# A change to a kernel

A Trainium2 kernel in Tile. Each change is traced through the code before it is run; then its result is given, and at the end why.

## The inputs

From the reference program:

~~~python
D_MODEL = 1024
BATCH = 1
SEQ = 1024
DEPTH = 1
DEC_BATCH = 8
DEC_SEQ = 1
PAST_LEN = 256
PAGE_SIZE = 128
HEAD_DIM = 64
HPG = 4
GROUPS = ((128, 1), (512, 4), (2048, 16))
N_HEADS = len(GROUPS) * HPG
ATTN_W = N_HEADS * HEAD_DIM
ATTN_OUT_W = HPG * HEAD_DIM
D_CONV = D_MODEL
CONV_K = 31
D_FF = int(math.ceil(8 * D_MODEL / 3 / 256)) * 256
D_PLE = 256
N_BUCKETS = 32
MAX_DIST = 2048
BLK = 128
EPS = 1e-6
NEG = -1e30
SCALE = HEAD_DIM ** -0.5
IN_SPLITS = (ATTN_W, 2 * ATTN_W, 3 * ATTN_W, 3 * ATTN_W + 2 * D_CONV)
IN_W = 3 * ATTN_W + 2 * D_CONV + 2 * D_MODEL
kernel_name = 'hybrid_dilated_attn_conformer_conv_decoder_step'
_drawn_inputs = setup_inputs
def setup_inputs(seed: int = 0) -> dict:
    key = jax.random.key(seed)
    ks = jax.random.split(key, 32)
    f32 = jnp.float32
    def nrm(k, shape, scale):
        return scale * jax.random.normal(k, shape, f32)
    def gain(k, shape):
        return 1.0 + 0.05 * jax.random.normal(k, shape, f32)
    cl = [min(w, PAST_LEN) for (w, _) in GROUPS]
    return {
        'x_prompt': nrm(ks[0], (BATCH, SEQ, D_MODEL), 1.0),
        'x_sample': nrm(ks[1], (DEC_BATCH, DEC_SEQ, D_MODEL), 1.0),
        'p_prompt': nrm(ks[2], (DEPTH, BATCH, SEQ, D_PLE), 1.0),
        'p_sample': nrm(ks[3], (DEPTH, DEC_BATCH, DEC_SEQ, D_PLE), 1.0),
        'cache_kv_w128': nrm(ks[4], (DEPTH, DEC_BATCH, cl[0], 2, HPG, HEAD_DIM), 1.0),
        'cache_kv_w512': nrm(ks[5], (DEPTH, DEC_BATCH, cl[1], 2, HPG, HEAD_DIM), 1.0),
        'cache_kv_w2048': nrm(ks[6], (DEPTH, DEC_BATCH, cl[2], 2, HPG, HEAD_DIM), 1.0),
        'state_conv': nrm(ks[7], (DEPTH, DEC_BATCH, CONV_K - 1, D_CONV), 0.5),
        'rel_bias': nrm(ks[8], (N_BUCKETS, N_HEADS), 0.5),
        'norm_mix_pre': gain(ks[9], (DEPTH, D_MODEL)),
        'w_in': nrm(ks[10], (DEPTH, D_MODEL, IN_W), D_MODEL ** -0.5),
        'conv_w': nrm(ks[11], (DEPTH, CONV_K, D_CONV), CONV_K ** -0.5),
        'conv_b': nrm(ks[12], (DEPTH, D_CONV), 0.02),
        'conv_ln_g': gain(ks[13], (DEPTH, D_CONV)),
        'conv_ln_b': nrm(ks[14], (DEPTH, D_CONV), 0.02),
        'w_conv_out': nrm(ks[15], (DEPTH, D_CONV, D_MODEL), D_CONV ** -0.5),
        'w_attn_out': nrm(ks[16], (DEPTH, ATTN_OUT_W, D_MODEL), ATTN_OUT_W ** -0.5),
        'w_out': nrm(ks[17], (DEPTH, D_MODEL, D_MODEL), D_MODEL ** -0.5),
        'norm_mix_post': gain(ks[18], (DEPTH, D_MODEL)),
        'norm_ffn_pre': gain(ks[19], (DEPTH, D_MODEL)),
        'w_ffn_in': nrm(ks[20], (DEPTH, D_MODEL, 2 * D_FF), D_MODEL ** -0.5),
        'w_ffn_out': nrm(ks[21], (DEPTH, D_FF, D_MODEL), D_FF ** -0.5),
        'norm_ffn_post': gain(ks[22], (DEPTH, D_MODEL)),
        'ple_norm': gain(ks[23], (DEPTH, D_MODEL)),
        'w_ple_gate': nrm(ks[24], (DEPTH, D_MODEL, D_MODEL), D_MODEL ** -0.5),
        'w_ple_proj': nrm(ks[25], (DEPTH, D_PLE, D_MODEL), D_PLE ** -0.5),
    }
def setup_inputs(seed=0):
    import zlib
    import numpy as np
    out = dict(_drawn_inputs(seed))
    spreads = {}
    factors = {'conv_ln_b': 3.47, 'ple_norm': 23.245}
    for name, (base, spread) in spreads.items():
        noise = np.random.default_rng([zlib.crc32(name.encode()), seed]).standard_normal(out[name].shape)
        drawn = base * np.exp(spread * noise) if base else spread * noise
        out[name] = jnp.asarray(drawn.astype(out[name].dtype))
    for name, factor in factors.items():
        out[name] = (out[name] * factor).astype(out[name].dtype)
    return out
~~~

## The kernel

This version passes the check below. Parts that the changes do not touch are left out, as marked.

~~~python
from collections import deque
from contextlib import ExitStack
import numpy as np
import concourse.bass as bass
import concourse.tile as tile
from concourse import mybir
from concourse._compat import with_exitstack
from concourse.masks import make_identity
F32 = mybir.dt.float32
F32R = mybir.dt.float32r
AF = mybir.ActivationFunctionType
ALU = mybir.AluOpType
AX = mybir.AxisListType
P = 128
S = 1024
NS = 8
T = S + NS
D = 1024
KT = D // P
DFF = 2816
EPS = 1e-6
NEG = -1e30
GROUPS = ((128, 1), (512, 4), (2048, 16))
CH = ((0, 384), (384, 384), (768, 264))
CW = 384
SLOT = 1056
NSLOT = 42
NRAW = 3
LOW = 0
BUD = 2.6
CYCLES = [x for i in range(6) for x in (("t", i), ("u", i + 2))]
HID = (4, 4, 4, 4, 4, 2)
@with_exitstack
def decoder_step(ctx: ExitStack, tc: tile.TileContext, ins, outs):
    nc = tc.nc
    PSUM = bass.MemoryType.PSUM
    def pool(name, bufs, space=None):
        if space is None:
            return ctx.enter_context(tc.tile_pool(name=name, bufs=bufs))
        return ctx.enter_context(tc.tile_pool(name=name, bufs=bufs, space=space))
# ... lines 41 to 50 left out
    def nm(s):
        uid[0] += 1
        return f"{s}_{uid[0]}"
    def act(s, dt=F32):
        return actp.tile([P, SLOT], dt, tag="act", name=nm(s))
    def sc(s, shape=(P, 512)):
        return scp.tile(list(shape), F32, tag="sc", name=nm(s))
    def rl(s):
        return rlp.tile([P, CW], F32, tag="rl", name=nm(s))
    def bank():
        return psg.tile([P, 512], F32, tag="g", name=nm("g"))
    ALLM = ["m", "S0", "S1", "PT", "O"]
    mtags = deque(ALLM)
    def misc():
        nonlocal mtags
        mtags.rotate(-1)
        return psa.tile([P, 512], F32, tag=mtags[-1], name=nm("m"))
    V, A, G, TE, SY = nc.vector, nc.scalar, nc.gpsimd, nc.tensor, nc.sync
    caches = [ins["cache_kv_w128"][0], ins["cache_kv_w512"][0], ins["cache_kv_w2048"][0]]
    state = ins["state_conv"]
    xT_in, pT_in = ins["xT"], ins["pT"]
    w_in, w_conv_out, w_out = ins["w_in"], ins["w_conv_out"], ins["w_out"]
    w_ffn_in, w_ple_gate = ins["w_ffn_in"], ins["w_ple_gate"]
    w_attn_out, w_ffn_out, w_ple_proj = ins["w_attn_out"], ins["w_ffn_out"], ins["w_ple_proj"]
    yT, kTo, vTo = outs["yT"], outs["kT"], outs["vT"]
    kvs = outs["kvs"]
    cvp, cvs = outs["cvp"], outs["cvs"]
    def scratch(name, shape):
        return dram.tile(list(shape), F32, name=name)
    d_gA = scratch("d_gA", (KT, P, T))
    d_gB = scratch("d_gB", (KT, P, T))
    d_mA = scratch("d_mA", (KT, P, T))
    d_x1 = scratch("d_x1", (KT, P, T))
    d_o = scratch("d_o", (3, 2, P, S))
    d_bias = [scratch(f"d_bias{g}", (P, 4, 384)) for g in range(3)]
    d_qkv = scratch("d_qkv", (P, 3, 768))
    ident = const.tile([P, P], F32, name="ident")
    make_identity(nc, ident)
    ones1 = const.tile([P, 1], F32, name="ones1")
    V.memset(ones1, 1.0)
    onesD = const.tile([P, P], F32, name="onesD")
    V.memset(onesD, 1.0 / D)
    mhalf = const.tile([P, 4], F32, name="mhalf")
    V.memset(mhalf, -0.5)
    ysp = const.tile([P, KT, NS], F32, name="ysp")
    taps = const.tile([P, KT, 31], F32, name="taps")
    vecs = const.tile([P, 8, KT], F32, name="vecs")
    NMs = [const.tile([P, 32], F32, name=f"nm{g}") for g in range(3)]
    Ls = [const.tile([P, 32], F32, name=f"l{g}") for g in range(3)]
    osm = const.tile([P, 2, NS], F32, name="osm")
    cc = const.tile([P, 44], F32, name="cc")
    (V_MIXPRE, V_CONVB, V_LNG, V_LNB, V_MIXPOST, V_FFNPRE, V_FFNPOST, V_PLE) = range(8)
    wq = []
    wt = {}
    w_emitted = [0, 0]
    def w_cols(w, c0, nk=KT):
        wq.append((w[c0 // P], nk))
        return len(wq) - 1
    def w_rows(w, k):
        wq.append((w[k * P:(k + 1) * P, :].rearrange("p (f m) -> p f m", m=P), 8))
        return len(wq) - 1
    raws = {}
    def ensure(i):
        i = min(i, len(wq) - 1)
        while w_emitted[1] <= i:
            while w_emitted[0] < min(w_emitted[1] + NRAW, len(wq)):
                j = w_emitted[0]
                src, n = wq[j]
                r = rawp.tile([P, 8 * P], F32, tag="raw", name=nm("raw"))
                SY.dma_start(r[:, :n * P].rearrange("p (k m) -> p k m", m=P), src)
                raws[j] = r
                w_emitted[0] += 1
            j = w_emitted[1]
            r, n = raws.pop(j), wq[j][1]
            hi, lo = act("wh", F32R), act("wl", F32R)
            A.activation(hi[:, :n * P], r[:, :n * P], AF.Copy)
            V.tensor_sub(lo[:, :n * P], r[:, :n * P], hi[:, :n * P].bitcast(F32))
            wt[j] = tuple(x[:, :n * P].rearrange("p (k m) -> p k m", m=P) for x in (hi, lo))
            w_emitted[1] += 1
    def W(i):
        return wt[i]
    bg = deque()
    def pump(us):
        tc.cur_priority += LOW
        while us > 0 and bg:
            try:
                us -= next(bg[0]) or 1.0
            except StopIteration:
                bg.popleft()
        tc.cur_priority -= LOW
    chains = []
    def tick():
        for ch in list(chains):
            ch[1] -= 1
            if ch[1] <= 0:
                try:
                    ch[1] = next(ch[0])
                except StopIteration:
                    chains.remove(ch)
    def drain_bg():
        pump(10 ** 9)
    def mm3(ps, n, hi_w, lo_w, xh, xl, first, last):
        TE.matmul(ps, hi_w, xh, start=first, stop=False)
        TE.matmul(ps, hi_w, xl, start=False, stop=False)
        TE.matmul(ps, lo_w, xh, start=False, stop=last)
    def gemm_bank(wi, xs, c, nk=KT):
        t0, n = CH[c]
        ps = bank()
        sp = W(wi)
        for k in range(nk):
            xh, xl = xs[k]
            mm3(ps[:, :n], n, sp[0][:, k], sp[1][:, k],
                xh[:, t0:t0 + n], xl[:, t0:t0 + n], k == 0, k == nk - 1)
        return ps
    def gemm_bank_rows(wis, f, xs, c):
        t0, n = CH[c]
        ps = bank()
        nk = len(wis)
        for k in range(nk):
            xh, xl = xs[k]
            sp = W(wis[k])
            mm3(ps[:, :n], n, sp[0][:, f], sp[1][:, f],
                xh[:, t0:t0 + n], xl[:, t0:t0 + n], k == 0, k == nk - 1)
        return ps
    def split_to(src, hi, lo, c):
        t0, n = CH[c]
        A.activation(hi[:, t0:t0 + n], src, AF.Copy)
        V.tensor_sub(lo[:, t0:t0 + n], src, hi[:, t0:t0 + n].bitcast(F32))
    def tok_blocks(c):
        n = CH[c][1]
        return [(b, b * P, min(P, n - b * P)) for b in range((n + P - 1) // P)]
    def token_rstd(acc, c):
        ps = misc()
        for b, o, n in tok_blocks(c):
            TE.transpose(ps[:n, o:o + P], acc[:, o:o + n], ident)
        cs = colp.tile([P, 3], F32, tag="col", name=nm("cs"))
        pv = ps[:, :CW].rearrange("p (b f) -> p b f", f=P)
        if c == 2:
            V.memset(cs, 1.0)
            V.tensor_reduce(cs[:, :2], pv[:, :2], axis=AX.X, op=ALU.add)
            V.tensor_reduce(cs[:NS, 2:3], pv[:NS, 2:3], axis=AX.X, op=ALU.add)
        else:
            V.tensor_reduce(cs, pv, axis=AX.X, op=ALU.add)
        r0 = colp.tile([P, 3], F32, tag="col", name=nm("r0"))
        V.tensor_scalar(r0, cs, 1.0 / D, EPS, op0=ALU.mult, op1=ALU.add)
        r1 = colp.tile([P, 3], F32, tag="col", name=nm("r1"))
        G.tensor_tensor(r1, r0, mhalf[:, :3], op=ALU.pow)
        return r1
    def bcast_cols(r1, c):
        rb = misc()
        for b, o, n in tok_blocks(c):
            TE.matmul(rb[:, o:o + n], r1[:n, b:b + 1].to_broadcast([n, P]), ident[:n, :n],
                      start=True, stop=True)
        return rb
    class SumSq:
        def __init__(self, c, slot=False):
            self.n, self.acc = CH[c][1], [None, None]
            self.pair = act("acc") if slot else None
        def add(self, f, src):
            n, e = self.n, f % 2
            if self.acc[e] is None:
                self.acc[e] = rl("acc") if self.pair is None else self.pair[:, e * CW:(e + 1) * CW]
                A.activation(self.acc[e][:, :n], src, AF.Square)
                return
            sq = sc("sq")
            A.activation(sq[:, :n], src, AF.Square)
            (G if e else V).tensor_add(self.acc[e][:, :n], self.acc[e][:, :n], sq[:, :n])
        def total(self):
            n = self.n
            V.tensor_add(self.acc[0][:, :n], self.acc[0][:, :n], self.acc[1][:, :n])
            return self.acc[0]
    def split_alt(src, hi, lo, c, f):
        t0, n = CH[c]
        A.activation(hi[:, t0:t0 + n], src, AF.Copy)
        (G if f % 2 else V).tensor_sub(lo[:, t0:t0 + n], src, hi[:, t0:t0 + n].bitcast(F32))
    def split_scaled(src, g, hi, lo, c):
        t0, n = CH[c]
        A.activation(hi[:, t0:t0 + n], src, AF.Identity, scale=g)
        V.scalar_tensor_tensor(lo[:, t0:t0 + n], src, g, hi[:, t0:t0 + n].bitcast(F32),
                               op0=ALU.mult, op1=ALU.subtract)
    def chunk_slots(name):
        sl = [act(name) for _ in range(4)]
        return sl, [sl[f // 2][:, f % 2 * CW:(f % 2 + 1) * CW] for f in range(KT)]
    def load_chunk(sl, src, c):
        t0, n = CH[c]
        for i, s in enumerate(sl):
            SY.dma_start(s[:, :2 * CW].rearrange("p (f t) -> p f t", t=CW)[:, :, :n],
                         src[2 * i:2 * i + 2, :, t0:t0 + n].rearrange("f p t -> p f t"))
    U0 = 2304
    wi_gate, wi_a, wi_qkv = {}, {}, {}
    triples = [(g, hp) for g in range(3) for hp in range(2)]
    for i in range(2):
        wi_gate[i] = w_cols(w_in, U0 + D + i * P)
        wi_a[i] = w_cols(w_in, U0 + i * P)
    for kind, i in CYCLES:
        if kind == "u":
            wi_gate[i] = w_cols(w_in, U0 + D + i * P)
            wi_a[i] = w_cols(w_in, U0 + i * P)
        else:
            g, hp = triples[i]
# ... lines 251 to 259 left out
    for G_ in HID:
        gu = []
        for j in range(0, G_, 2):
            gu.append([(w_cols(w_ffn_in, (h0 + j + e) * P), w_cols(w_ffn_in, DFF + (h0 + j + e) * P))
                       for e in range(2)])
        wi_ff.append((gu, [w_rows(w_ffn_out, h0 + j) for j in range(G_)]))
        h0 += G_
    wi_pp = [w_rows(w_ple_proj, k) for k in range(2)]
    wi_P = [w_cols(w_ple_gate, i * P) for i in range(KT)]
    xin = {}
    def vec(v, f):
        return vecs[:, v, f:f + 1]
    def load_x(c):
        xin[c] = chunk_slots("xin")
        load_chunk(xin[c][0], xT_in, c)
    load_x(0)
    SY.dma_start(vecs, ins["vecs"])
    ensure(1)
    load_x(1)
    ensure(3)
    load_x(2)
    SY.dma_start(cc, ins["cc"])
    SY.dma_start(taps, ins["taps"])
    hs = [(act("hh", F32R), act("hl", F32R)) for _ in range(KT)]
    def first_norm(c):
        n = CH[c][1]
        xs = xin[c][1]
        sq = SumSq(c)
        for f in range(KT):
            sq.add(f, xs[f][:, :n])
        yield 1
        r1 = token_rstd(sq.total(), c)
        yield 1
        rb = bcast_cols(r1, c)
        for f in range(KT):
            hf = sc("hf")
            V.scalar_tensor_tensor(hf[:, :n], xs[f][:, :n], vec(V_MIXPRE, f), rb[:, :n],
                                   op0=ALU.mult, op1=ALU.mult)
            split_alt(hf[:, :n], hs[f][0], hs[f][1], c, f)
            if f % 4 == 3:
                yield 1
    for _ in first_norm(0):
        pass
    def setup():
        strow = [act("strow") for _ in range(2)]
        for i in range(2):
            SY.dma_start(strow[i][:120, :D], state[i * 4:(i + 1) * 4].rearrange("b t c -> (b t) c"))
        for cp in range(4):
            ps = misc()
            for e in range(2):
                for i in range(2):
                    ct = cp * 2 + e
                    TE.transpose(ps[:, (e * 2 + i) * 120:(e * 2 + i + 1) * 120],
                                 strow[i][:120, ct * P:(ct + 1) * P], ident[:120, :120])
            pr = sc("stp")
            for e in range(2):
                ct = cp * 2 + e
# ... lines 317 to 319 left out
            V.tensor_reduce(ysp[:, cp * 2:cp * 2 + 2, :],
                            pr[:, :480].rearrange("p (c b t) -> p c b t", c=2, t=30),
                            axis=AX.X, op=ALU.add)
            for e in range(2):
                ct = cp * 2 + e
                V.tensor_scalar(ysp[:, ct], ysp[:, ct], vec(V_CONVB, ct), None, op0=ALU.add)
            yield
        tab = colp.tile([33, 12], F32, tag="tab", name="tab", bufs=1)
        V.memset(tab, 1.0)
        SY.dma_start(tab[:32], ins["rel_bias"])
        for g in range(3):
            oh = sc("oh", (32, 130))
            SY.dma_start(oh, ins["oh"][:, g])
            for h in range(4):
                ps = misc()
                TE.matmul(ps[:, :130], tab[:32, g * 4 + h:g * 4 + h + 1].to_broadcast([32, P]), oh,
                          start=True, stop=True)
                r = sc("brow", (P, 384))
                G.memset(r, NEG)
# ... lines 339 to 371 left out
    sbias = const.tile([P, 64], F32, name="sbias")
    ys = [None] * KT
    ysum = [None]
    def conv(ct, z, t38):
# ... lines 376 to 395 left out
        yield 1.3
    def pos_views(dst, src, g, t0, n):
        npr = min(n, S - t0)
        if g == 0:
# ... lines 400 to 412 left out
    def stat_col(g, blk, head):
        if g == 0:
            return blk * 4 + head
        if g == 1:
            return (blk % 2) * 16 + head * 4 + blk // 2
        return (blk // 4) * 16 + head * 4 + blk % 4
    def o_view(o, g, blk):
        if g == 0:
            return o[:, blk * P:(blk + 1) * P]
        if g == 1:
            r, half = blk // 2, blk % 2
            return o[:, :S].rearrange("p (l r) -> p r l", r=4)[:, r, half * P:(half + 1) * P]
        j, r = blk // 4, blk % 4
        return o[:, :S].rearrange("p (l j i r) -> p j r i l", j=2, i=2, r=4)[:, j, r]
    def attn_steps(g, hp, qT, kT, vtok, oT, release):
        for blk in range(8):
# ... lines 429 to 431 left out
            def qk(blk=blk, prev=prev, ko=ko, st=st):
                k0 = (blk - 1) * P if prev else blk * P
                nk = 256 - ko
                sp = [psa.tile([P, 512], F32, tag=f"S{h}", name=nm("S")) for h in range(2)]
# ... lines 436 to 452 left out
            def pt(prev=prev, st=st):
                ps = psa.tile([P, 512], F32, tag="PT", name=nm("PT"))
# ... lines 455 to 466 left out
            def pv(blk=blk, prev=prev, st=st):
                ps = psa.tile([P, 512], F32, tag="O", name=nm("O"))
# ... lines 469 to 483 left out
    def attn_slot():
        new = steps.popleft() if steps else None
        if len(flight) > 1 and flight[1] is not None:
            flight[1][2]()
        if len(flight) > 1:
            flight.pop()
        if new is not None:
            new[0]()
        if flight and flight[0] is not None:
            flight[0][1]()
        flight.appendleft(new)
    def attn_busy():
        return bool(steps) or any(f is not None for f in flight)
    def qkv_out(i, j, src, dstT):
        g, hp = triples[i]
        ps = misc()
# ... lines 500 to 510 left out
    def kv_prompt_out(g, hp, dst, srcT):
        d = dst[g][hp]
        if g == 0:
            SY.dma_start(d, srcT[:, S - P:S])
        elif g == 1:
            SY.dma_start(d.rearrange("p (r l) -> p r l", r=4),
                         srcT[:, :S].rearrange("p (r l) -> p r l", r=4)[:, :, P:])
        else:
            SY.dma_start(d, srcT[:, :S])
    def to_tok(srcT, name):
        tok = act(name)
        for b0 in range(0, 8, 4):
            ps = misc()
            for e in range(4):
                TE.transpose(ps[:, e * P:(e + 1) * P], srcT[:, (b0 + e) * P:(b0 + e + 1) * P], ident)
            A.activation(tok[:, b0 * P:(b0 + 4) * P], ps, AF.Copy)
        return tok
    held = {}
    def triple_bank(i, j, c):
        g, hp = triples[i]
        t0, n = CH[c]
        if c == 0:
            held[j] = act("qkv"[j] + "T")
        ps = gemm_bank(wi_qkv[i, j], hs, c)
        for dst, src in pos_views(held[j], ps, g, t0, n):
            A.activation(dst, src, AF.Copy, scale=0.125 if j == 0 else 1.0)
    def triple_done(i):
        g, hp = triples[i]
        qT, kT, vT = held[0], held[1], held[2]
        for j in range(3):
            qkv_out(i, j, None, held[j])
        vtok = to_tok(vT, "vtok")
        kv_prompt_out(g, hp, vTo, vT)
        kv_prompt_out(g, hp, kTo, kT)
        oT = act("oT")
        attn_steps(g, hp, qT, kT, vtok, oT, None)
    ohl = []
    def sample_attention():
        qkv = act("sq")
        SY.dma_start(qkv[:, :768], d_qkv[:, 0, :])
        score = colp.tile([P, 16, 4], F32, tag="score", name="score", bufs=1)
# ... lines 552 to 555 left out
        def load_kv(qi, t):
            kt = act("skv")
            kv = kt[:, :1024].rearrange("p (s f) -> p s f", s=4)
            if qi < 2:
                SY.dma_start(kv, c0[:, qi * 4:(qi + 1) * 4, t, :])
            elif qi == 2:
                SY.dma_start(kv, c1[:, :, 0, t, :])
            else:
                SY.dma_start(kv[:, 0], c2[:, 0, t, :])
                SY.dma_start(kt[:, 256:1024], d_qkv[:, 1 + t, :])
            return kt, kv
        def qv(g):
            return qkv[:, g * 256:(g + 1) * 256].rearrange("p (s f) -> p s f", s=1)
# ... lines 569 to 583 left out
        mx = colp.tile([P, 4], F32, tag="smx", name="smx", bufs=1)
        V.tensor_reduce(mx, score.rearrange("p s h -> p h s"), axis=AX.X, op=ALU.max)
        ps = misc()
        TE.transpose(ps[:4, :P], mx, ident)
        m4 = colp.tile([4, NS], F32, tag="m4", name="m4", bufs=1)
        V.tensor_reduce(m4, ps[:4, :P].rearrange("h (b k) -> h b k", k=16), axis=AX.X, op=ALU.max)
        m4x = colp.tile([4, NS, 16], F32, tag="m4x", name="m4x", bufs=1)
        V.tensor_copy(m4x, m4.rearrange("h (b o) -> h b o", o=1).to_broadcast([4, NS, 16]))
        ps = misc()
        TE.transpose(ps[:, :4], m4x.rearrange("h b k -> h (b k)"), ident[:4, :4])
        yield
        mb = colp.tile([P, 1, 4], F32, tag="mb", name="mb", bufs=1)
# ... lines 596 to 598 left out
        l4 = colp.tile([P, 4], F32, tag="l4", name="l4", bufs=1)
        V.tensor_reduce(l4, score.rearrange("p s h -> p h s"), axis=AX.X, op=ALU.add)
        yield
        acc = act("sacc")
# ... lines 603 to 615 left out
        ps = misc()
# ... lines 617 to 621 left out
        rd = colp.tile([P, 16], F32, tag="srd", name="srd", bufs=1)
# ... lines 623 to 625 left out
    def combine():
# ... lines 627 to 631 left out
        for which, src in ((0, NMs), (1, Ls)):
# ... lines 633 to 655 left out
            if which == 0:
                M = act("cM")
# ... lines 658 to 676 left out
        fh, fl = act("fh", F32R), act("fl", F32R)
        A.activation(fh[:16, :768], fv, AF.Copy)
        V.tensor_sub(fl[:16, :768], fv, fh[:16, :768].bitcast(F32))
        for hp in range(2):
            o3 = []
            for g in range(3):
                o = act("ogl")
                SY.dma_start(o[:, :S], d_o[g, hp])
                o3.append(o)
            ovs = [o[:, :S].rearrange("p (l r) -> p r l", r=4) for o in o3]
            for rp in range(2):
                for g in range(3):
                    ps = misc()
                    for e in range(2):
                        r1 = rp * 2 + e
                        for x in (fh, fl):
                            TE.matmul(ps[:, e * 256:(e + 1) * 256],
                                      sel[:16, (hp * 4 + r1) * P:(hp * 4 + r1 + 1) * P],
                                      x[:16, g * 256:(g + 1) * 256], start=x is fh, stop=x is fl)
                    v = ovs[g][:, rp * 2:rp * 2 + 2, :]
                    V.tensor_mul(v, v, ps.rearrange("p (r l) -> p r l", r=2))
# ... lines 698 to 700 left out
            V.tensor_copy(o3[0][:, S:T], osm[:, hp])
            hi, lo = act("oh", F32R), act("ol", F32R)
            A.activation(hi[:, :T], o3[0][:, :T], AF.Copy)
            V.tensor_sub(lo[:, :T], o3[0][:, :T], hi[:, :T].bitcast(F32))
            ohl.append((hi, lo))
            yield
    mtags = deque(["m"])
    def u_banks(i, c, sig):
        t0, n = CH[c]
        ps = gemm_bank(wi_gate[i], hs, c)
        s = rl("sg")
        A.activation(s[:, :n], ps[:, :n], AF.Sigmoid)
        sig[i, c] = s
    def a_banks(i, c, sig, zs):
        t0, n = CH[c]
        if c == 0:
            z = act("z")
            G.memset(z[:, :30], 0.0)
            zs[i] = z, colp.tile([P, 38], F32, tag="t38", name=nm("t38"), bufs=4)
        z, t38 = zs[i]
        ps = gemm_bank(wi_a[i], hs, c)
        s = sig.pop((i, c))
        npr = min(n, S - t0)
        V.tensor_mul(z[:, 30 + t0:30 + t0 + npr], ps[:, :npr], s[:, :npr])
        if c < 2:
            return
        V.tensor_mul(t38, ps[:, 226:264], s[:, 226:264])
        ps = misc()
        TE.transpose(ps[:38, :P], t38, ident)
        r = sc("zrow", (38, P))
        A.activation(r, ps[:38, :P], AF.Copy)
        SY.dma_start(cvp[:, i * P:(i + 1) * P], r[:30, :])
        SY.dma_start(cvs[:, 29, i * P:(i + 1) * P], r[30:38, :])
        bg.append(conv(i, z, t38))
    def u_pair(i):
        sig, zs = {}, {}
        for c in range(3):
            ensure(wi_gate[i] + 1)
            u_banks(i, c, sig)
            pump(BUD)
        for c in range(3):
            ensure(wi_a[i] + 1)
            a_banks(i, c, sig, zs)
            attn_slot()
            pump(BUD)
    def first_pairs():
        sig, zs = {}, {}
        for c in range(3):
            if c < 2:
                chains.append([first_norm(c + 1), 0])
            for i in range(2):
                if c == 0 and i == 0:
                    ensure(wi_a[1])
                u_banks(i, c, sig)
                tick()
                if c == 2:
                    ensure(wi_a[1] + 1 + 2 * i)
                a_banks(i, c, sig, zs)
                tick()
                if c == 2:
                    ensure(wi_a[1] + 2 + 2 * i)
        while chains:
            tick()
        xin.clear()
    def triple(i):
        for j in range(3):
            for c in range(3):
                ensure(wi_qkv[i, j] + 1)
                triple_bank(i, j, c)
                attn_slot()
                pump(BUD)
        while attn_busy():
            attn_slot()
        triple_done(i)
        if i == 5:
            bg.append(sample_attention())
    first_pairs()
    bg.appendleft(setup())
    for kind, i in CYCLES:
        (u_pair if kind == "u" else triple)(i)
    while attn_busy():
        attn_slot()
    def layer_norm():
        for c in range(3):
            t0, n = CH[c]
            mb = misc()
            TE.matmul(mb[:, :n], onesD, ysum[0][:, t0:t0 + n], start=True, stop=True)
            sq = SumSq(c)
            for f in range(KT):
                yv = ys[f][:, t0:t0 + n]
                V.tensor_sub(yv, yv, mb[:, :n])
                sq.add(f, yv)
                if f % 2:
                    yield
            r1 = token_rstd(sq.total(), c)
            yield
            rb = bcast_cols(r1, c)
# ... lines 798 to 818 left out
    def swish():
        for c in range(3):
            t0, n = CH[c]
            for f in range(KT):
                split_alt(ys[f][:, t0:t0 + n], ss[f][0], ss[f][1], c, f)
                yield
    bg.append(swish())
    ensure(wi_A[1])
    for c in range(3):
        t0, n = CH[c]
        for f in range(KT):
            ga = rl("ga")
            SY.dma_start(ga[:, :n], d_gA[f, :, t0:t0 + n])
            ps = gemm_bank_rows(wi_A, f, ohl, c)
            o = sc("mA")
            V.tensor_mul(o[:, :n], ps[:, :n], ga[:, :n])
            SY.dma_start(d_mA[f, :, t0:t0 + n], o[:, :n])
            pump(1)
    drain_bg()
    def blocks(wis, fn, per):
        for b0 in range(0, len(wis), per):
            blk = wis[b0:b0 + per]
            for c in range(3):
                for e, wi in enumerate(blk):
                    if c == 0:
                        ensure(wi + (1 if e + 1 < per else 0))
                    fn(b0 + e, wi, c)
                    if c == 2:
                        ensure(blk[-1] + 1 + min(e, 3))
    mixs = [(act("mh", F32R), act("ml", F32R)) for _ in range(KT)]
    def c_bank(f, wi, c):
        t0, n = CH[c]
        gb, ma = rl("gb"), rl("ma")
        SY.dma_start(gb[:, :n], d_gB[f, :, t0:t0 + n])
        SY.dma_start(ma[:, :n], d_mA[f, :, t0:t0 + n])
        ps = gemm_bank(wi, ss, c)
        V.tensor_mul(gb[:, :n], ps[:, :n], gb[:, :n])
        V.tensor_add(gb[:, :n], gb[:, :n], ma[:, :n])
        split_to(gb[:, :n], mixs[f][0], mixs[f][1], c)
    blocks(wi_C, c_bank, 4)
    def norm_chain(c, ms, sq, v_post, d_res, v_pre, dsts, d_save):
        t0, n = CH[c]
        yield 1
        r1 = token_rstd(sq.total(), c)
        yield 1
        rb = bcast_cols(r1, c)
        sq2 = SumSq(c)
        for f in range(KT):
            mv = ms[f][:, t0:t0 + n]
            if f % 2 == 0:
                res = act("res")
                SY.dma_start(res[:, :2 * CW].rearrange("p (f t) -> p f t", t=CW)[:, :, :n],
                             d_res[f:f + 2, :, t0:t0 + n].rearrange("f p t -> p f t"))
            V.scalar_tensor_tensor(mv, mv, vec(v_post, f), rb[:, :n], op0=ALU.mult, op1=ALU.mult)
            V.tensor_add(mv, mv, res[:, f % 2 * CW:f % 2 * CW + n])
            sq2.add(f, mv)
            if d_save is not None:
                SY.dma_start(d_save[f, :, t0:t0 + n], mv)
            else:
                split_scaled(mv, vec(v_pre, f), dsts[f][0], dsts[f][1], c)
            if f % 4 == 3:
                yield 1
        r1 = token_rstd(sq2.total(), c)
        yield 1
        rb = bcast_cols(r1, c)
        if d_save is None:
            A.activation(rbs[:, t0:t0 + n], rb[:, :n], AF.Copy)
            return
        for f in range(KT):
            hf = sc("hf")
            V.scalar_tensor_tensor(hf[:, :n], ms[f][:, t0:t0 + n], vec(v_pre, f), rb[:, :n],
                                   op0=ALU.mult, op1=ALU.mult)
            split_alt(hf[:, :n], dsts[f][0], dsts[f][1], c, f)
            if f % 4 == 3:
                yield 1
    ms = [act("mo") for _ in range(KT)]
    accs = [None] * 3
    def o_bank(f, wi, c):
        t0, n = CH[c]
        if f == 0:
            accs[c] = SumSq(c)
        ps = gemm_bank(wi, mixs, c)
        A.activation(ms[f][:, t0:t0 + n], ps[:, :n], AF.Copy)
        accs[c].add(f, ms[f][:, t0:t0 + n])
        tick()
        if f == KT - 1:
            chains.append([norm_chain(c, ms, accs[c], V_MIXPOST, xT_in, V_FFNPRE, mixs, d_x1), 0])
    blocks(wi_O, o_bank, 8)
    h2 = mixs
    def cache_copies():
        for g in range(3):
            Lg = caches[g].shape[1]
            for b in range(NS):
                tc.keep_in_program_order(
                    SY.dma_start(kvs[g][b, :Lg - 1].rearrange("s t h d -> s (t h d)"),
                                 caches[g][b, 1:].rearrange("s t h d -> s (t h d)")))
                yield 4
        for b in range(NS):
            tc.keep_in_program_order(SY.dma_start(cvs[b, :29, :], state[b, 1:, :]))
            yield 4
    chains.append([cache_copies(), 40])
    hid = [(act("uh", F32R), act("ul", F32R)) for _ in range(4)]
    fac = [act("fa") for _ in range(KT)]
    def gu_pair(pi, e, wg, wu, c):
        t0, n = CH[c]
        ps = gemm_bank(wg, h2, c)
        tick()
        s = sc("sl")
        A.activation(s[:, :n], ps[:, :n], AF.Silu)
        ps = gemm_bank(wu, h2, c)
        tick()
        V.tensor_mul(s[:, :n], ps[:, :n], s[:, :n])
        hh, hl = hid[pi * 2 + e]
        split_to(s[:, :n], hh, hl, c)
    def ffn_out(gi, wo, f, c):
        t0, n = CH[c]
        ps = gemm_bank_rows(wo, f, hid[:len(wo)], c)
        fv = fac[f][:, t0:t0 + n]
        if gi == 0:
            V.tensor_copy(fv, ps[:, :n])
        else:
            V.tensor_add(fv, fv, ps[:, :n])
        if f % 2:
            tick()
    for gi, (gu, wo) in enumerate(wi_ff[:-1]):
        for pi, pairs in enumerate(gu):
            nxt = gu[pi + 1][0][0] if pi + 1 < len(gu) else wo[0]
            for c in range(3):
                for e, (wg, wu) in enumerate(pairs):
                    if c == 0:
                        ensure(wu + (1 if e == 0 else 0))
                    gu_pair(pi, e, wg, wu, c)
                    if c == 2:
                        ensure(nxt + 2 * e + 1)
        ensure(wo[-1])
        for c in range(3):
            for f in range(KT):
                ffn_out(gi, wo, f, c)
        ensure(wo[-1] + 3)
    gu, wo = wi_ff[-1]
    gi = len(wi_ff) - 1
    def last_hidden(c):
        for e, (wg, wu) in enumerate(gu[0]):
            ensure(wu + 1)
            gu_pair(0, e, wg, wu, c)
    def last_out(c):
        ensure(wo[-1])
        accs[c] = SumSq(c)
        for f in range(KT):
            ffn_out(gi, wo, f, c)
            t0, n = CH[c]
            accs[c].add(f, fac[f][:, t0:t0 + n])
        chains.append([norm_chain(c, fac, accs[c], V_FFNPOST, d_x1, V_PLE, h2, None), 0])
    rbs = act("rbs")
    last_hidden(0)
    for c in range(3):
        if c < 2:
            last_hidden(c + 1)
        last_out(c)
    pTs = []
    def load_p():
        for k in range(2):
            pin = act("pin")
            SY.dma_start(pin[:, :T], pT_in[k])
            h, l = act("pTh", F32R), act("pTl", F32R)
            A.activation(h[:, :T], pin[:, :T], AF.Copy)
            V.tensor_sub(l[:, :T], pin[:, :T], h[:, :T].bitcast(F32))
            pTs.append((h, l))
    load_p()
    def p_bank(f, wi, c):
        t0, n = CH[c]
        ps = gemm_bank(wi, h2, c)
        tick()
        g = sc("pg")
        V.tensor_mul(g[:, :n], ps[:, :n], rbs[:, t0:t0 + n])
        A.activation(g[:, :n], g[:, :n], AF.Sigmoid)
        ps = gemm_bank_rows(wi_pp, f, pTs, c)
        V.tensor_mul(g[:, :n], g[:, :n], ps[:, :n])
        yv = fac[f][:, t0:t0 + n]
        V.tensor_add(yv, yv, g[:, :n])
        SY.dma_start(yT[f, :, t0:t0 + n], yv)
    blocks(wi_P, p_bank, 4)
def _t5_bucket(dist):
    n_b, max_d = 32, 2048
    dist = np.asarray(dist).astype(np.int32)
    ex = n_b // 2
    d = np.maximum(dist, 1).astype(np.float32)
    large = ex + np.floor(np.log(d / ex) / np.log(max_d / ex) * (n_b - ex)).astype(np.int32)
    large = np.minimum(large, n_b - 1)
    return np.where(dist < ex, dist, large).astype(np.int32)
def _constants():
    oh = np.zeros((32, 3, 130), np.float32)
    for g, (win, dil) in enumerate(GROUPS):
        for i in range(129):
            oh[int(_t5_bucket((128 - i) * dil)), g, i] = 1.0
    ohs = np.zeros((33, 16, P), np.float32)
    for kc in range(16):
        for s in range(16):
            if s < 8:
                j, dil = 128 - (kc * 8 + s), 1
            elif s < 12:
                j, dil = 64 - (kc * 4 + s - 8), 4
            elif s == 12:
                j, dil = 16 - kc, 16
            else:
                j, dil = 0, 1
            for b in range(NS):
                ohs[int(_t5_bucket(j * dil)), s, b * 16 + kc] = 1.0
                if s > 12 and kc:
                    ohs[32, s, b * 16 + kc] = NEG
    cc = np.zeros((P, 44), np.float32)
# ... lines 1030 to 1039 left out
_INS = ['x_prompt', 'x_sample', 'p_prompt', 'p_sample', 'cache_kv_w128', 'cache_kv_w512', 'cache_kv_w2048',
# ... lines 1041 to 1043 left out
_TILED = ('w_in', 'w_conv_out', 'w_out', 'w_ffn_in', 'w_ple_gate')
_VECS = ('norm_mix_pre', 'conv_b', 'conv_ln_g', 'conv_ln_b', 'norm_mix_post', 'norm_ffn_pre',
         'norm_ffn_post', 'ple_norm')
_OUTS = {'yT': (KT, P, T), 'kT0': (2, P, 128), 'kT1': (2, P, 512), 'kT2': (2, P, 1024),
# ... lines 1048 to 1066 left out
def _rows(k, v, g):
    n = k.shape[2]
    r = np.stack([k.reshape(256, n).T, v.reshape(256, n).T], 1)
    if g == 1:
        r = r.reshape(4, n // 4, 2, 256).swapaxes(0, 1)
    elif g == 2:
        r = r.reshape(2, 4, 2, n // 16, 2, 256).transpose(3, 0, 2, 1, 4, 5)
    return np.ascontiguousarray(r).reshape(1, 1, n, 2, 4, 64)
def kernel(**inputs):
# ... lines 1076 to 1080 left out
    arrays, ins, outs = {}, {}, {}
    for name, a in laid.items():
        arrays[f"in_{name}_dram"] = a
        ins[name] = nc.dram_tensor(f"in_{name}_dram", a.shape, mybir.dt.from_np(a.dtype), kind="ExternalInput").ap()
    for name, shape in _OUTS.items():
        outs[name] = nc.dram_tensor(f"out_{name}_dram", shape, F32, kind="ExternalOutput").ap()
# ... lines 1087 to 1097 left out
~~~

## The check

Each version is built for the chip and then run in the instruction-level simulator with its race detector on. The run must end, and the outputs must be finite and agree with the reference within bounds. A version can fail by a data race, a semaphore race, a deadlock, NaN or inf, wrong values, a read of memory that it has not written, or a refusal by the build. The simulator fills memory that was never written with NaN and refuses most reads of bytes that still belong to an earlier tile. Tile gives a tile its slot at its first write; tiles of one tag take their slots in the order in which the code first writes them, while other ready work may be reordered; a deadlock over slots is found when the kernel is built.

## Change 1, to the kernel above

~~~diff
--- before.py
+++ after.py
@@ -28,6 +28,8 @@
 NRAW = 3
 LOW = 0
 BUD = 2.6
+RATE = 0.7
+POOLX = True
 CYCLES = [x for i in range(6) for x in (("t", i), ("u", i + 2))]
 HID = (4, 4, 4, 4, 4, 2)
 @with_exitstack
@@ -81,6 +83,7 @@
     d_gB = scratch("d_gB", (KT, P, T))
     d_mA = scratch("d_mA", (KT, P, T))
     d_x1 = scratch("d_x1", (KT, P, T))
+    d_pp = scratch("d_pp", (KT, P, T))
     d_o = scratch("d_o", (3, 2, P, S))
     d_bias = [scratch(f"d_bias{g}", (P, 4, 384)) for g in range(3)]
     d_qkv = scratch("d_qkv", (P, 3, 768))
@@ -138,15 +141,17 @@
             except StopIteration:
                 bg.popleft()
         tc.cur_priority -= LOW
-    chains = []
-    def tick():
-        for ch in list(chains):
-            ch[1] -= 1
-            if ch[1] <= 0:
+    chains = deque()
+    def tick(us):
+        if chains:
+            ch = chains[0]
+            ch[1] += us * RATE
+            while ch[1] > 0:
                 try:
-                    ch[1] = next(ch[0])
+                    ch[1] -= next(ch[0])
                 except StopIteration:
-                    chains.remove(ch)
+                    chains.popleft()
+                    break
     def drain_bg():
         pump(10 ** 9)
     def mm3(ps, n, hi_w, lo_w, xh, xl, first, last):
@@ -214,7 +219,7 @@
                 return
             sq = sc("sq")
             A.activation(sq[:, :n], src, AF.Square)
-            (G if e else V).tensor_add(self.acc[e][:, :n], self.acc[e][:, :n], sq[:, :n])
+            (G if e and POOLX else V).tensor_add(self.acc[e][:, :n], self.acc[e][:, :n], sq[:, :n])
         def total(self):
             n = self.n
             V.tensor_add(self.acc[0][:, :n], self.acc[0][:, :n], self.acc[1][:, :n])
@@ -222,7 +227,7 @@
     def split_alt(src, hi, lo, c, f):
         t0, n = CH[c]
         A.activation(hi[:, t0:t0 + n], src, AF.Copy)
-        (G if f % 2 else V).tensor_sub(lo[:, t0:t0 + n], src, hi[:, t0:t0 + n].bitcast(F32))
+        (G if f % 2 and POOLX else V).tensor_sub(lo[:, t0:t0 + n], src, hi[:, t0:t0 + n].bitcast(F32))
     def split_scaled(src, g, hi, lo, c):
         t0, n = CH[c]
         A.activation(hi[:, t0:t0 + n], src, AF.Identity, scale=g)
@@ -272,8 +277,9 @@
     def load_x(c):
         xin[c] = chunk_slots("xin")
         load_chunk(xin[c][0], xT_in, c)
+    SY.dma_start(vecs, ins["vecs"])
     load_x(0)
-    SY.dma_start(vecs, ins["vecs"])
+    ensure(0)
     ensure(1)
     load_x(1)
     ensure(3)
@@ -287,19 +293,36 @@
         sq = SumSq(c)
         for f in range(KT):
             sq.add(f, xs[f][:, :n])
-        yield 1
+            yield 0.3
         r1 = token_rstd(sq.total(), c)
-        yield 1
+        yield 1.5
         rb = bcast_cols(r1, c)
         for f in range(KT):
             hf = sc("hf")
             V.scalar_tensor_tensor(hf[:, :n], xs[f][:, :n], vec(V_MIXPRE, f), rb[:, :n],
                                    op0=ALU.mult, op1=ALU.mult)
             split_alt(hf[:, :n], hs[f][0], hs[f][1], c, f)
-            if f % 4 == 3:
-                yield 1
-    for _ in first_norm(0):
-        pass
+            yield 0.8
+    rb0 = rl("rb0")
+    def start_norm():
+        xs = xin[0][1]
+        for f in range(KT):
+            split_scaled(xs[f], vec(V_MIXPRE, f), hs[f][0], hs[f][1], 0)
+        sq = SumSq(0)
+        for f in range(KT):
+            sq.add(f, xs[f])
+        yield 1
+        r1 = token_rstd(sq.total(), 0)
+        yield 1
+        rb = bcast_cols(r1, 0)
+        A.activation(rb0, rb[:, :CW], AF.Copy)
+    def start_again():
+        xs = xin[0][1]
+        for f in range(KT):
+            hf = sc("hf")
+            V.scalar_tensor_tensor(hf[:, :CW], xs[f], vec(V_MIXPRE, f), rb0, op0=ALU.mult, op1=ALU.mult)
+            split_alt(hf[:, :CW], hs[f][0], hs[f][1], 0, f)
+            yield 0.8
     def setup():
         strow = [act("strow") for _ in range(2)]
         for i in range(2):
@@ -705,22 +728,28 @@
             ohl.append((hi, lo))
             yield
     mtags = deque(["m"])
-    def u_banks(i, c, sig):
-        t0, n = CH[c]
-        ps = gemm_bank(wi_gate[i], hs, c)
+    def u_banks(i, c, sig, rb=None, ps=None):
+        t0, n = CH[c]
+        ps = ps or gemm_bank(wi_gate[i], hs, c)
         s = rl("sg")
-        A.activation(s[:, :n], ps[:, :n], AF.Sigmoid)
+        if rb is not None:
+            V.tensor_mul(s[:, :n], ps[:, :n], rb)
+            A.activation(s[:, :n], s[:, :n], AF.Sigmoid)
+        else:
+            A.activation(s[:, :n], ps[:, :n], AF.Sigmoid)
         sig[i, c] = s
-    def a_banks(i, c, sig, zs):
+    def a_banks(i, c, sig, zs, rb=None, ps=None):
         t0, n = CH[c]
         if c == 0:
             z = act("z")
             G.memset(z[:, :30], 0.0)
             zs[i] = z, colp.tile([P, 38], F32, tag="t38", name=nm("t38"), bufs=4)
         z, t38 = zs[i]
-        ps = gemm_bank(wi_a[i], hs, c)
+        ps = ps or gemm_bank(wi_a[i], hs, c)
         s = sig.pop((i, c))
         npr = min(n, S - t0)
+        if rb is not None:
+            V.tensor_mul(s, s, rb)
         V.tensor_mul(z[:, 30 + t0:30 + t0 + npr], ps[:, :npr], s[:, :npr])
         if c < 2:
             return
@@ -745,22 +774,37 @@
             pump(BUD)
     def first_pairs():
         sig, zs = {}, {}
-        for c in range(3):
-            if c < 2:
-                chains.append([first_norm(c + 1), 0])
+        ch = start_norm()
+        next(ch)
+        open_ = {}
+        for n_, w in enumerate((wi_gate[0], wi_a[0], wi_gate[1])):
+            ensure(n_)
+            open_[w] = gemm_bank(w, hs, 0)
+            if n_ < 2:
+                next(ch, None)
+        chains.append([first_norm(1), 0])
+        u_banks(0, 0, sig, rb0, open_[wi_gate[0]])
+        a_banks(0, 0, sig, zs, rb0, open_[wi_a[0]])
+        u_banks(1, 0, sig, rb0, open_[wi_gate[1]])
+        tick(15)
+        ensure(3)
+        a_banks(1, 0, sig, zs, rb0)
+        tick(5)
+        ensure(wi_a[1])
+        chains.append([start_again(), 0])
+        chains.append([first_norm(2), 0])
+        for c in range(1, 3):
             for i in range(2):
-                if c == 0 and i == 0:
-                    ensure(wi_a[1])
                 u_banks(i, c, sig)
-                tick()
+                tick(5)
                 if c == 2:
                     ensure(wi_a[1] + 1 + 2 * i)
                 a_banks(i, c, sig, zs)
-                tick()
+                tick(5)
                 if c == 2:
                     ensure(wi_a[1] + 2 + 2 * i)
         while chains:
-            tick()
+            tick(5)
         xin.clear()
     def triple(i):
         for j in range(3):
@@ -858,9 +902,8 @@
     blocks(wi_C, c_bank, 4)
     def norm_chain(c, ms, sq, v_post, d_res, v_pre, dsts, d_save):
         t0, n = CH[c]
-        yield 1
         r1 = token_rstd(sq.total(), c)
-        yield 1
+        yield 4
         rb = bcast_cols(r1, c)
         sq2 = SumSq(c)
         for f in range(KT):
@@ -874,12 +917,12 @@
             sq2.add(f, mv)
             if d_save is not None:
                 SY.dma_start(d_save[f, :, t0:t0 + n], mv)
+                yield 1.3
             else:
                 split_scaled(mv, vec(v_pre, f), dsts[f][0], dsts[f][1], c)
-            if f % 4 == 3:
-                yield 1
+                yield 1.8
         r1 = token_rstd(sq2.total(), c)
-        yield 1
+        yield 3
         rb = bcast_cols(r1, c)
         if d_save is None:
             A.activation(rbs[:, t0:t0 + n], rb[:, :n], AF.Copy)
@@ -889,8 +932,7 @@
             V.scalar_tensor_tensor(hf[:, :n], ms[f][:, t0:t0 + n], vec(v_pre, f), rb[:, :n],
                                    op0=ALU.mult, op1=ALU.mult)
             split_alt(hf[:, :n], dsts[f][0], dsts[f][1], c, f)
-            if f % 4 == 3:
-                yield 1
+            yield 0.8
     ms = [act("mo") for _ in range(KT)]
     accs = [None] * 3
     def o_bank(f, wi, c):
@@ -900,7 +942,7 @@
         ps = gemm_bank(wi, mixs, c)
         A.activation(ms[f][:, t0:t0 + n], ps[:, :n], AF.Copy)
         accs[c].add(f, ms[f][:, t0:t0 + n])
-        tick()
+        tick(n / 100)
         if f == KT - 1:
             chains.append([norm_chain(c, ms, accs[c], V_MIXPOST, xT_in, V_FFNPRE, mixs, d_x1), 0])
     blocks(wi_O, o_bank, 8)
@@ -912,24 +954,24 @@
                 tc.keep_in_program_order(
                     SY.dma_start(kvs[g][b, :Lg - 1].rearrange("s t h d -> s (t h d)"),
                                  caches[g][b, 1:].rearrange("s t h d -> s (t h d)")))
-                yield 4
+                yield
         for b in range(NS):
             tc.keep_in_program_order(SY.dma_start(cvs[b, :29, :], state[b, 1:, :]))
-            yield 4
-    chains.append([cache_copies(), 40])
+            yield
+    copies = cache_copies()
     hid = [(act("uh", F32R), act("ul", F32R)) for _ in range(4)]
     fac = [act("fa") for _ in range(KT)]
     def gu_pair(pi, e, wg, wu, c):
         t0, n = CH[c]
         ps = gemm_bank(wg, h2, c)
-        tick()
+        tick(n / 100)
         s = sc("sl")
         A.activation(s[:, :n], ps[:, :n], AF.Silu)
         ps = gemm_bank(wu, h2, c)
-        tick()
         V.tensor_mul(s[:, :n], ps[:, :n], s[:, :n])
         hh, hl = hid[pi * 2 + e]
         split_to(s[:, :n], hh, hl, c)
+        tick(n / 100 - 1)
     def ffn_out(gi, wo, f, c):
         t0, n = CH[c]
         ps = gemm_bank_rows(wo, f, hid[:len(wo)], c)
@@ -938,8 +980,6 @@
             V.tensor_copy(fv, ps[:, :n])
         else:
             V.tensor_add(fv, fv, ps[:, :n])
-        if f % 2:
-            tick()
     for gi, (gu, wo) in enumerate(wi_ff[:-1]):
         for pi, pairs in enumerate(gu):
             nxt = gu[pi + 1][0][0] if pi + 1 < len(gu) else wo[0]
@@ -950,6 +990,8 @@
                     gu_pair(pi, e, wg, wu, c)
                     if c == 2:
                         ensure(nxt + 2 * e + 1)
+                    elif gi:
+                        next(copies, None)
         ensure(wo[-1])
         for c in range(3):
             for f in range(KT):
@@ -957,6 +999,7 @@
         ensure(wo[-1] + 3)
     gu, wo = wi_ff[-1]
     gi = len(wi_ff) - 1
+    rbs = act("rbs")
     def last_hidden(c):
         for e, (wg, wu) in enumerate(gu[0]):
             ensure(wu + 1)
@@ -969,31 +1012,40 @@
             t0, n = CH[c]
             accs[c].add(f, fac[f][:, t0:t0 + n])
         chains.append([norm_chain(c, fac, accs[c], V_FFNPOST, d_x1, V_PLE, h2, None), 0])
-    rbs = act("rbs")
     last_hidden(0)
     for c in range(3):
         if c < 2:
             last_hidden(c + 1)
         last_out(c)
-    pTs = []
-    def load_p():
-        for k in range(2):
-            pin = act("pin")
-            SY.dma_start(pin[:, :T], pT_in[k])
-            h, l = act("pTh", F32R), act("pTl", F32R)
-            A.activation(h[:, :T], pin[:, :T], AF.Copy)
-            V.tensor_sub(l[:, :T], pin[:, :T], h[:, :T].bitcast(F32))
-            pTs.append((h, l))
-    load_p()
+    def pp_chunk(c):
+        t0, n = CH[c]
+        pin, h, l = act("pin"), act("pTh", F32R), act("pTl", F32R)
+        pv, hv, lv = (x[:, :2 * CW].rearrange("p (k t) -> p k t", t=CW)[:, :, :n] for x in (pin, h, l))
+        SY.dma_start(pv, pT_in[:, :, t0:t0 + n].rearrange("k p t -> p k t"))
+        A.activation(hv, pv, AF.Copy)
+        V.tensor_sub(lv, pv, hv.bitcast(F32))
+        ensure(wi_pp[1])
+        for f in range(KT):
+            ps = bank()
+            for k in range(2):
+                sp = W(wi_pp[k])
+                mm3(ps[:, :n], n, sp[0][:, f], sp[1][:, f], hv[:, k], lv[:, k], k == 0, k == 1)
+            o = rl("pp")
+            A.activation(o[:, :n], ps[:, :n], AF.Copy)
+            SY.dma_start(d_pp[f, :, t0:t0 + n], o[:, :n])
+            tick(n / 400)
+    for c in range(3):
+        pp_chunk(c)
     def p_bank(f, wi, c):
         t0, n = CH[c]
+        pp = rl("ppr")
+        SY.dma_start(pp[:, :n], d_pp[f, :, t0:t0 + n])
         ps = gemm_bank(wi, h2, c)
-        tick()
+        tick(n / 100 - 1)
         g = sc("pg")
         V.tensor_mul(g[:, :n], ps[:, :n], rbs[:, t0:t0 + n])
         A.activation(g[:, :n], g[:, :n], AF.Sigmoid)
-        ps = gemm_bank_rows(wi_pp, f, pTs, c)
-        V.tensor_mul(g[:, :n], g[:, :n], ps[:, :n])
+        V.tensor_mul(g[:, :n], g[:, :n], pp[:, :n])
         yv = fac[f][:, t0:t0 + n]
         V.tensor_add(yv, yv, g[:, :n])
         SY.dma_start(yT[f, :, t0:t0 + n], yv)
~~~

### Trace

**Step 1. The diff, hunk by hunk.**
- Constants: adds `RATE = 0.7` and `POOLX = True`.
- Scratch: adds the DRAM tile `d_pp`, shape (KT, P, T).
- `tick(us)`: `chains` becomes a deque. Only the head chain advances, on credit `us * RATE`.
- `SumSq.add`, `split_alt`: the engine choice gains `and POOLX`.
- Start: `vecs` is loaded before `load_x(0)`, and `ensure(0)` is added.
- `first_norm`: finer yields. New `rb0` (tag `rl`), `start_norm` and `start_again` write `hs` columns 0..383.
- `u_banks`, `a_banks`: optional `rb` and `ps`.
- `first_pairs`: three open `g` banks, then ticks of 15 and 5, chunks 1 and 2 afterwards.
- `norm_chain`: new yield costs. `o_bank` and `gu_pair` tick by `n / 100`; `ffn_out` no longer ticks.
- `cache_copies` is pulled by `next(copies, None)`. `rbs` is named earlier.
- `load_p` is replaced by `pp_chunk`, which goes through `d_pp`; `p_bank` reads `d_pp` into an `rl` tile.

**Step 2. Constants and engine choice.** With `POOLX` true, both expressions select the same engine as before. Closed.

**Step 3. Does `start_norm` precede its readers?** `next(ch)` runs the eight `split_scaled(xs[f], ...)` calls and the squares. They write all 384 columns of chunk 0 in eight hi/lo pairs. `load_chunk` gave 384 columns, and `vecs` is loaded first. At `n_` = 0, `ensure(0)` and bank gate0 come first, then `token_rstd`. At `n_` = 1, bank a0, then `bcast_cols` and `rb0`. At `n_` = 2, bank gate1. `rb0` is written before `u_banks(0, 0, ..., rb0, ...)`.

**Step 4. Is the delayed scale right algebraically?** The banks hold W·(g·x). The gate path computes `ps * rb` and then the sigmoid. The a path multiplies `s` by `rb` and then by `ps`, giving rstd·W(g·x)·sigmoid. Both match the old result. Each instruction has one PSUM input. Truthiness of `ps or gemm_bank(...)` depends on the tile class; nothing printed makes it false.

**Step 5. Is chunk 1 of `hs` complete before `u_banks(0, 1, sig)`?** The chain is `first_norm(1)`, credit 0. `tick(15)` adds 10.5. Eight yields of 0.3 leave 8.1, the 1.5 leaves 6.6, and eight of 0.8 leave 0.2. That is above 0, so one more `next` ends and pops it. All eight f are emitted. `tick(5)` then finds an empty deque. Chunk 1 is closed by this count.

**Step 6. Is chunk 2 of `hs` complete before `u_banks(0, 2, sig)`?** The deque is now `start_again`, `first_norm(2)`, both at credit 0. Trip c = 1 has four ticks, each of 5 × 0.7 = 3.5.
- Tick 1, `start_again`: 3.5, 2.7, 1.9, 1.1, 0.3, -0.5. This emits f = 0..4.
- Tick 2: the credit is 3.0, then 2.2, 1.4, 0.6 for f = 5..7. The next `next` raises StopIteration, followed by `popleft` and `break`. The remaining 0.6 is dropped.
- Tick 3, `first_norm(2)`: 3.5 less eight times 0.3 is 1.1, so the `token_rstd` step runs and costs 1.5. The credit is -0.4.
- Tick 4: the credit is 3.1. `bcast_cols` and f = 0 leave 2.3, f = 1 leaves 1.5, f = 2 leaves 0.7, and f = 3 leaves -0.1. The loop stops.

The trip c = 2, i = 0 begins at once with `u_banks(i, c, sig)`, before any further tick. It calls `gemm_bank(wi_gate[0], hs, 2)`, whose loop `for k in range(nk)` runs k = 0..7 and reads `xh[:, 768:1032]`. For k = 4..7 those columns have no write emitted. `split_alt` for f = 4..7 of chunk 2 comes only in the next tick, after the matmuls.

**Step 7. Could dependencies repair step 6?** Tile orders accesses from the traced order. A write traced after the read is a WAR successor, so it waits for the matmul and cannot supply it. The tile already has its slot from chunk 0, so the slot rule does not block the read.

**Step 8. What do those bytes hold?** The `act` tiles first written before this point are 12 for `xin`, 2 for each of weights 0..3 (8), and 16 for `hs`. The total is 36, under NSLOT = 42, and the `z` tiles come after chunk 0 of `hs`. So the `hs` slots were never used by an earlier tile. Only columns 0..767 of `hs[4..7]` have been written. Columns 768..1031 hold the simulator's NaN fill. The matmul of k = 4 puts NaN into the bank, and `A.activation(..., AF.Sigmoid)` and `z` carry it on to the convolution and `cvp`/`cvs`.

**Step 9. Does the mixing norm have the same hole?** `norm_chain` for chunks 0 and 1 costs 4 + 10.4 + 3 + 6.4 = 23.8. `o_bank` gives 2.688 per tick at c = 1; eight make 21.504. At c = 2 each gives 1.848. The second brings 25.2 and ends chain 0, and six remain for chain 1, 11.088. The first `gu_pair` calls at c = 0 give 2 × (2.688 + 1.988) = 9.352, a total of 20.44. Less 17.4, 3.04 is left, enough for f = 0..3 of the last loop. `gu_pair(0, 0, ..., 1)` then reads `h2` chunk 1, whose f = 4..7 still hold `mixs`. That would be stale, finite data: wrong values, a second fault met later.

**Step 10. Remaining places.** `pp_chunk` writes `d_pp[f, :, t0:t0 + n]` for all f and c before `p_bank` reads it. `pv`, `hv` and `lv` cover k = 0, 1 and n columns, and 2 × 384 fits in 1056. `ps` is a one-bank tile and the accumulation has one start. `rbs` still gets its slot at its first write, inside the final chains. `next(copies, None)`: there are 24 + 8 = 32 yields. gi = 1..4 gives two pairs × two c × two e × 4 = 32 pulls, each emitting one copy, so all 32 are emitted.

**Step 11. Slots of `rl` and banks.** The depths of those pools sit in lines 41 to 50, which are left out, so no count is made. Three open `g` banks need three slots only to be held at the same time. With five `psa` tags in eight banks, three is what could remain.

**Step 12. Weighing.** The fault of step 6 depends on fixed Python arithmetic, so it occurs on every schedule, ahead of step 9 in program order. The bytes are untouched memory in fresh slots. They are not another tile's data, so no refusal over ownership is due, and the fill comes through a matmul. The forecast is that NaN turns up in the chunk 2 gate bank. The nearest alternative is a report of the unwritten read itself.

Verdict before the run: it produces NaN or inf (chance of passing: 4 in 100).

### Result

The version read memory that it had not written, or went out of bounds.

~~~text
RuntimeError: Attempt to read data for sbuf tensor hh_35_176 (id: 55) accessed memory that's uninitialized
~~~

## Trying a fix

Step 6 found this fault: `hh_35_176` carries number 35, which by the printed `nm` calls is the hi tile of `hs[4]`, read at k = 4 in chunk 2 with `split_alt` for f = 4..7 not yet emitted. The same slip stands at step 9 and in `p_bank`, where chain 1 has only 5.964 of credit.

~~~diff
--- before.py
+++ after.py
@@ -795,4 +795,6 @@
         chains.append([first_norm(2), 0])
         for c in range(1, 3):
+            while c == 2 and chains:
+                tick(5)
             for i in range(2):
                 u_banks(i, c, sig)
@@ -985,4 +987,6 @@
             nxt = gu[pi + 1][0][0] if pi + 1 < len(gu) else wo[0]
             for c in range(3):
+                while len(chains) > 2 - c:
+                    tick(5)
                 for e, (wg, wu) in enumerate(pairs):
                     if c == 0:
@@ -1039,4 +1043,6 @@
     def p_bank(f, wi, c):
         t0, n = CH[c]
+        while len(chains) > 2 - c:
+            tick(5)
         pp = rl("ppr")
         SY.dma_start(pp[:, :n], d_pp[f, :, t0:t0 + n])
~~~

Each loop finishes the chains that produce chunk c before a bank reads it. `tick` stops at one chain's end, so later chunks stay interleaved. The `m` bank of `rb` is released before `a_banks` needs it at c = 2, and residual, `ms` and `rl` tiles are released no later than before. The remaining risk is a depth in the left-out pools or another fault behind the first; both look small. Chance of passing: 87 in 100.

The patched version passed the check.

The run confirms that the patched version passes; it was not run on a chip. The patch cures the fault, since each loop traces what chunk c needs before its bank reads it. It gives up interleaving the forced remainder, such as f = 4..7 of `first_norm(2)`, with the matmuls. The loops in the FFN and `p_bank` rest on recounts, as no run tested a hunk alone. The numbering of `hh_35_176` assumes that `uid` starts at 0, which left-out lines set.

## Why change 1 failed

The rule comes from the code and the message: a tile's bytes need a write traced before the read, and a budget of credits gives no such order by itself. In the first kernel every tick counted down every chain, and four ticks per chunk matched the four yields of `first_norm`.

A chip would be harmed: the code issues the matmul before the writes, so it multiplies leftover SBUF bytes (not run).

The trace in hindsight. The fault was found, but the predicted symptom was not: the run stopped at the read itself. Step 6 decided it, and its credits recount exactly. False in outcome is step 8, "The matmul of k = 4 puts NaN into the bank", with step 12's forecast of NaN in the gate bank: the checker refused the uninitialized `hh` operand first. Step 12 did name that report as the nearest alternative. Step 9's second fault recounts (20.44 less 17.4 leaves 3.04, f = 0..3) but was not reached; the patched version closes it with `while len(chains) > 2 - c` in the FFN loop. Step 10 missed a third hole of the same kind in `p_bank`: chunk 1's `norm_chain` needs more than 16.6 credits before its last split of `h2` is traced, and a further `yield 3` lies before `rbs`. The same loop in `p_bank` closes that one. Step 11 rested on left-out pool depths; the patched version builds with them. Step 4's doubt about `ps or gemm_bank(...)` does no harm to the values: were `ps` taken as false, the same product would be computed again, since `start_again` has not yet rewritten chunk 0 of `hs`. The patched version passes with that form, which does not show which branch ran.

To carry over. When generators that write a later operand are advanced by a cost budget from one queue, sum the credits up to each reader, counting the chains queued ahead and any credit lost at a pop, and look for a forced finish before the read.
